# A change to a kernel

A Trainium2 kernel in Tile. Each change is traced through the code before it is run; then its result is given, and at the end why.

## The inputs

From the reference program:

~~~python
D_MODEL = 1024
BATCH = 1
SEQ = 1024
DEPTH = 1
CHUNK = 64
HEAD_DIM = 64
RWKV_WIDTH = D_MODEL // 2
RWKV_HEADS = RWKV_WIDTH // HEAD_DIM
SC_WIDTH = D_MODEL // 4
SC_KERNEL = 3
CF_WIDTH = D_MODEL // 4
CF_KERNEL = 31
MIX_WIDTH = RWKV_WIDTH + SC_WIDTH + CF_WIDTH
IN_WIDTH = 3 * RWKV_WIDTH + 3 * SC_WIDTH + 2 * CF_WIDTH
DECAY_RANK = 64
ICLR_RANK = 64
GATE_RANK = 128
FFN_HIDDEN = ((8 * D_MODEL + 3 * 256 - 1) // (3 * 256)) * 256
NORM_EPS = 1e-6
LN_EPS = 1e-5
GN_EPS = 64e-5
kernel_name = "hymba_rwkv7_shortconv_conformer_trunk"
_drawn_inputs = setup_inputs
def setup_inputs(seed: int = 0) -> dict:
    key = jax.random.key(seed)
    ks = iter(jax.random.split(key, 40))
    nrm = lambda shape, s: jax.random.normal(next(ks), shape, jnp.float32) * s
    unif = lambda shape: jax.random.uniform(next(ks), shape, jnp.float32)
    L = DEPTH
    return {
        "x": nrm((BATCH, SEQ, D_MODEL), 1.0),
        "w_in": nrm((L, D_MODEL, IN_WIDTH), D_MODEL ** -0.5),
        "mu_rkv": unif((L, 3 * RWKV_WIDTH)),
        "mu_wag": unif((L, 3, D_MODEL)),
        "w0": nrm((L, RWKV_WIDTH), 0.5),
        "w1": nrm((L, D_MODEL, DECAY_RANK), D_MODEL ** -0.5),
        "w2": nrm((L, DECAY_RANK, RWKV_WIDTH), 0.5 * DECAY_RANK ** -0.5),
        "a0": nrm((L, RWKV_WIDTH), 0.5),
        "a1": nrm((L, D_MODEL, ICLR_RANK), D_MODEL ** -0.5),
        "a2": nrm((L, ICLR_RANK, RWKV_WIDTH), 0.5 * ICLR_RANK ** -0.5),
        "g1": nrm((L, D_MODEL, GATE_RANK), D_MODEL ** -0.5),
        "g2": nrm((L, GATE_RANK, RWKV_WIDTH), GATE_RANK ** -0.5),
        "k_k": 0.85 + nrm((L, RWKV_WIDTH), 0.05),
        "k_a": 1.0 + nrm((L, RWKV_WIDTH), 0.05),
        "r_k": nrm((L, RWKV_HEADS, HEAD_DIM), 0.1),
        "lnx_g": 1.0 + nrm((L, RWKV_WIDTH), 0.05),
        "lnx_b": nrm((L, RWKV_WIDTH), 0.01),
        "sc_conv_w": nrm((L, SC_KERNEL, SC_WIDTH), SC_KERNEL ** -0.5),
        "cf_conv_w": nrm((L, CF_KERNEL, CF_WIDTH), CF_KERNEL ** -0.5),
        "cf_conv_b": nrm((L, CF_WIDTH), 0.01),
        "cf_ln_g": 1.0 + nrm((L, CF_WIDTH), 0.05),
        "cf_ln_b": nrm((L, CF_WIDTH), 0.01),
        "w_o": nrm((L, MIX_WIDTH, D_MODEL), MIX_WIDTH ** -0.5),
        "w_gate": nrm((L, D_MODEL, FFN_HIDDEN), D_MODEL ** -0.5),
        "w_up": nrm((L, D_MODEL, FFN_HIDDEN), D_MODEL ** -0.5),
        "w_down": nrm((L, FFN_HIDDEN, D_MODEL), FFN_HIDDEN ** -0.5),
        "pre_mix_g": 1.0 + nrm((L, D_MODEL), 0.05),
        "post_mix_g": 1.0 + nrm((L, D_MODEL), 0.05),
        "pre_ffn_g": 1.0 + nrm((L, D_MODEL), 0.05),
        "post_ffn_g": 1.0 + nrm((L, D_MODEL), 0.05),
    }
def setup_inputs(seed=0):
    import zlib
    import numpy as np
    out = dict(_drawn_inputs(seed))
    spreads = {}
    factors = {'k_k': 64.0,
     'lnx_b': 21.553,
     'cf_conv_b': 7.924,
     'cf_ln_g': 2.705,
     'cf_ln_b': 22.234,
     'w1': 3.142,
     'w2': 3.128,
     'k_a': 3.255,
     'lnx_g': 4.107}
    for name, (base, spread) in spreads.items():
        noise = np.random.default_rng([zlib.crc32(name.encode()), seed]).standard_normal(out[name].shape)
        drawn = base * np.exp(spread * noise) if base else spread * noise
        out[name] = __import__('jax').numpy.asarray(drawn.astype(out[name].dtype))
    for name, factor in factors.items():
        out[name] = (out[name] * factor).astype(out[name].dtype)
    return out
~~~

## The kernel

This version passes the check below. Parts that the changes do not touch are left out, as marked.

~~~python
import math
from contextlib import ExitStack, nullcontext
import concourse.bass as bass
import concourse.tile as tile
from concourse import mybir
from concourse._compat import with_exitstack
F32 = mybir.dt.float32
F32R = mybir.dt.float32r
AF = mybir.ActivationFunctionType
ALU = mybir.AluOpType
AX = mybir.AxisListType
PSUM = bass.MemoryType.PSUM
DRAM = bass.MemoryType.DRAM
T = 1024
D = 1024
H = 512
NH = T // H
KT = D // 128
HID = 2816
NHID = HID // 128
KAP = math.exp(-0.5)
C_ID, C_CEN, C_LN, C_MSTR, C_MINC, C_I64 = 0, 128, 256, 384, 448, 512
C_TT0, C_BIND, C_MSEL, C_RST = 576, 832, 834, 836
C_N = 1348
C_BONES = C_N
RATES = [1.45, 1.96, 1, 0.79, 1.01, 0.84, 0.65, 0.89, 1.45, 1.65]
WB = 4
DELAY = 3
PACE = 0.58
TAPS = 19
V_MU, V_A0, V_KK, V_KA, V_RK, V_LG, V_LB = 0, 12, 16, 20, 24, 28, 32
V_SC, V_CFW, V_CFB, V_CFG, V_CFLB, V_PRE, V_PREF, V_WAG, V_W0 = 36, 42, 104, 106, 108, 110, 118, 126, 150
V_N = 154
@with_exitstack
def tile_hymba_trunk(ctx, tc, x, w_in, vecs, w_l, w2, a2, g2, w_o, w_gate, w_up, w_down,
                     gains, consts, out):
    nc = tc.nc
    te, ve, sc, gp, sy = nc.tensor, nc.vector, nc.scalar, nc.gpsimd, nc.sync
    cp = ctx.enter_context(tc.tile_pool(name="const", bufs=1))
    dr = ctx.enter_context(tc.tile_pool(name="scratch", bufs=1, space=DRAM))
    tp = ctx.enter_context(tc.tile_pool(name="acts", bufs=2))
    wp = ctx.enter_context(tc.tile_pool(name="weights", bufs=2))
    mp = ctx.enter_context(tc.tile_pool(name="work", bufs=1))
    sp = ctx.enter_context(tc.tile_pool(name="small", bufs=3))
    pA = ctx.enter_context(tc.tile_pool(name="pA", bufs=2, space=PSUM))
    pB = ctx.enter_context(tc.tile_pool(name="pB", bufs=4, space=PSUM))
    pS = ctx.enter_context(tc.tile_pool(name="pS", bufs=1, space=PSUM))
    cst = cp.tile([128, C_N], F32, name="cst")
    vec = cp.tile([128, V_N], F32, name="vec")
    neg_half = cp.tile([128, 1], F32, name="neg_half")
    gp.memset(neg_half, -0.5)
    bones = cp.tile([128, 128], F32R, name="bones")
    ident = cst[:, C_ID:C_ID + 128]
    def v1(col):
        return vec[:, col:col + 1]
    RING = {"e": 4, "ez": 4, "ld": 4, "am": 3, "bv": 3, "sh": 2, "AR": 3, "Vtok": 3, "Lo": 2, "Atok": 2,
            "Td": 1, "ZA": 4, "AK": 2, "U": 1, "Tr": 1, "KB": 1, "Mg": 1, "yz": 1, "QM": 1, "Tc": 1, "tm": 1, "TT": 1, "hs": 1, "t2r": 1}
    def wt(name, tag, shape, dtype=F32):
        return mp.tile(shape, dtype, name=name, tag=tag, bufs=RING[tag])
    ycat = dr.tile([D, T], F32, name="ycat")
    x1d = dr.tile([T, D], F32, name="x1d")
    mixd = [[[dr.tile([128, H], F32, name=f"mix{g}_{p}_{h}") for h in range(NH)] for p in range(4)] for g in range(6)]
    def split(raw, hi, lo):
        sc.copy(hi, raw)
        ve.tensor_tensor(out=lo, in0=raw, in1=hi.bitcast(F32), op=ALU.subtract)
    def wsplit(raw, shape):
        hi = wp.tile(shape, F32R, name="whi", tag="whi", bufs=WB)
        lo = wp.tile(shape, F32R, name="wlo", tag="wlo", bufs=WB)
        split(raw, hi, lo)
        return hi, lo
    def weight(src, ahead=True):
        parts = []
        with tc.high_priority() if ahead else nullcontext():
            for q in range(2):
                raw = wp.tile([128, 4, 128], F32, name="wraw", tag="wraw", bufs=3)
                sy.dma_start(out=raw, in_=src[:, 4 * q:4 * q + 4, :])
                parts.append(wsplit(raw, [128, 4, 128]))
        return parts
    def mm_unit(ps, w, act, stop=True):
        for k in range(KT):
            hi, lo = w[k // 4]
            mm3(ps, hi[:, k % 4, :], lo[:, k % 4, :], act[:, 0, k, :], act[:, 1, k, :], k == 0, stop and k == KT - 1)
            yield 0.65
    def mm3(ps, lhi, llo, rhi, rlo, start, stop):
        te.matmul(ps, lhsT=lhi, rhs=rhi, start=start, stop=False)
        te.matmul(ps, lhsT=lhi, rhs=rlo, start=False, stop=False)
        te.matmul(ps, lhsT=llo, rhs=rhi, start=False, stop=stop)
    def rsqrt_rows(pool, ssq, n, name, eng=ve):
        var = pool.tile([128, 1], F32, name=name + "v", tag="rsv")
        eng.tensor_scalar(out=var, in0=ssq, scalar1=1.0 / n, scalar2=1e-6, op0=ALU.mult, op1=ALU.add)
        rs = pool.tile([128, 1], F32, name=name + "r", tag="rsr")
        gp.tensor_tensor(out=rs, in0=var, in1=neg_half, op=ALU.pow)
        return rs
    def transpose_split(rows, gcol, hi, lo):
        for k in range(KT):
            pt = pB.tile([128, H], F32, name="pt", tag="b")
            for j in range(4):
                te.transpose(pt[:, j * 128:(j + 1) * 128], rows[j][:, k * 128:(k + 1) * 128], ident)
            sc.activation(hi[:, k, :], pt, AF.Copy, scale=v1(gcol + k))
            ve.scalar_tensor_tensor(out=lo[:, k, :], in0=pt, scalar=v1(gcol + k), in1=hi[:, k, :].bitcast(F32),
                                    op0=ALU.mult, op1=ALU.subtract)
    hT = []
    rows = []
    def load_x(j):
        xt = wt("xt", "ZA" if j < 4 else ("KB", "Mg", "QM", "AR")[j - 4], [128, D])
        sy.dma_start(out=xt, in_=x[j * 128:(j + 1) * 128, :])
        rows.append(xt)
    def norm_half(h):
        for xt in rows[4 * h:4 * h + 4]:
            junk = wt("junk", "yz", [128, D])
            ssq = sp.tile([128, 1], F32, name="ssq", tag="ssq")
            sc.activation(junk, xt, AF.Square, accum_out=ssq)
            rs = rsqrt_rows(sp, ssq, D, "xn")
            ve.tensor_scalar(out=xt, in0=xt, scalar1=rs, scalar2=None, op0=ALU.mult)
        hh = tp.tile([128, 2, KT, H], F32R, name="hT", tag="T")
        transpose_split(rows[4 * h:4 * h + 4], V_PRE, hh[:, 0], hh[:, 1])
        hT.append(hh)
# ... lines 118 to 122 left out
    braw = mp.tile([128, 128], F32, name="braw", tag="e", bufs=RING["e"])
    sy.dma_start(out=braw, in_=consts[:, C_BONES:C_BONES + 128])
    sc.copy(bones, braw)
    def head_sums(src, name):
        hi = wt("hs", "hs", [128, H], F32R)
        lo = wt("hs", "ld", [128, H], F32R)
        sc.copy(hi, src)
        gp.tensor_tensor(out=lo, in0=src, in1=hi.bitcast(F32), op=ALU.subtract)
        ps = pb(name)
        te.matmul(ps, lhsT=bones, rhs=hi, start=True, stop=False)
        te.matmul(ps, lhsT=bones, rhs=lo, start=False, stop=True)
        return ps
    def t2(name, tag="e", w=H):
        return wt(name, tag, [128, w])
    def pb(name):
        return pB.tile([128, H], F32, name=name, tag="b")
    omu = mp.tile([128, 12], F32, name="omu")
    ve.tensor_scalar(out=omu, in0=vec[:, V_MU:V_MU + 12], scalar1=-1.0, scalar2=1.0, op0=ALU.mult, op1=ALU.add)
    oka = mp.tile([128, 4], F32, name="oka")
    ve.tensor_scalar(out=oka, in0=vec[:, V_KA:V_KA + 4], scalar1=-1.0, scalar2=1.0, op0=ALU.mult, op1=ALU.add)
    def unit(w, h, name, box):
        ps = pA.tile([128, H], F32, name=name, tag="a")
        yield from mm_unit(ps, w, hT[h])
        box.append(ps)
    def shift_tile(name, prev, n, tag="sh"):
        t = t2(name, tag, H + n)
        if prev is None:
            gp.memset(t[:, 0:n], 0.0)
        else:
            gp.tensor_copy(out=t[:, 0:n], in_=prev[:, H:H + n])
        return t
    def row_rstd(sqs, rhs, nrhs, scale, eps, name, tag="e"):
        pn = pB.tile([128, 4, nrhs], F32, name=name + "p", tag="b")
# ... lines 156 to 159 left out
        va = sp.tile([128, 4, nrhs], F32, name=name + "v", tag="va")
        ve.tensor_scalar(out=va, in0=pn, scalar1=scale, scalar2=eps, op0=ALU.mult, op1=ALU.add)
        rs = sp.tile([128, 4, nrhs], F32, name=name + "r", tag="rs")
        gp.tensor_tensor(out=rs, in0=va, in1=neg_half.unsqueeze(2).to_broadcast([128, 4, nrhs]), op=ALU.pow)
        rx = t2(name + "x", tag)
        gp.tensor_copy(out=rx.rearrange("p (j q c) -> p j q c", j=4, q=nrhs),
                       in_=rs.unsqueeze(3).to_broadcast([128, 4, nrhs, 128 // nrhs]))
        return rx
    def bcast_rows(rx, name):
        pr = pb(name)
        for j in range(4):
            te.transpose(pr[:, j * 128:(j + 1) * 128], rx[:, j * 128:(j + 1) * 128], ident)
        return pr
    cfa = [[None, None], [None, None]]
    def cf_group(i):
# ... lines 175 to 186 left out
        for h in range(NH):
# ... lines 188 to 198 left out
            u = mp.tile([128, H + 30], F32, name="cfu", tag=("ZA", "AR")[i], bufs=RING[("ZA", "AR")[i]])
# ... lines 200 to 205 left out
    def cf_taps(i, h, u):
        acc = t2("cfa", ("Vtok", "bv")[i])
        ve.tensor_scalar(out=acc, in0=u[:, 0:H], scalar1=v1(V_CFW + i * 31), scalar2=v1(V_CFB + i),
                         op0=ALU.mult, op1=ALU.add)
        for q in range(1, 31):
            ve.scalar_tensor_tensor(out=acc, in0=u[:, q:q + H], scalar=v1(V_CFW + i * 31 + q), in1=acc,
                                    op0=ALU.mult, op1=ALU.add)
            yield
        cfa[i][h] = acc
    taps = []
    pace = [0.0]
    def tap():
        pace[0] += PACE
        while pace[0] >= 1 and taps:
            pace[0] -= 1
            if next(taps[0], 1) is not None:
                taps.pop(0)
    def rest_taps():
        while taps:
            tap()
            yield 0
    def cf_units():
        for i in range(2):
            yield from cf_group(i)
    def cf_norms():
        rx = []
        for h in range(NH):
            rx.append(cf_center(h))
            for _ in range(3):
                yield 1.0
        for h in range(NH):
            cf_norm(h, rx[h])
            yield 2.0
    def cf_center(h):
        pm = pb("cfm")
        for i in range(2):
            te.matmul(pm, lhsT=cst[:, C_LN:C_LN + 128], rhs=cfa[i][h], start=(i == 0), stop=(i == 1))
        sqs = []
        for i in range(2):
            xc = cfa[i][h]
            ve.tensor_tensor(out=xc, in0=xc, in1=pm, op=ALU.subtract)
            sq = t2("cfq")
            sc.activation(sq, xc, AF.Square)
            sqs.append(sq)
        return row_rstd(sqs, cst[:, C_LN:C_LN + 2], 2, 1.0, 1e-5, "cfr", tag="am")
    def cf_norm(h, rx):
        pr = bcast_rows(rx, "cfb")
        for i in range(2):
            xc = cfa[i][h]
            ve.tensor_tensor(out=xc, in0=xc, in1=pr, op=ALU.mult)
            z = t2("cfz")
            sc.activation(z, xc, AF.Identity, scale=v1(V_CFG + i), bias=v1(V_CFLB + i))
            s = t2("cfg")
            sc.activation(s, xc, AF.Sigmoid, scale=v1(V_CFG + i), bias=v1(V_CFLB + i))
            gp.tensor_tensor(out=z, in0=z, in1=s, op=ALU.mult)
            sy.dma_start(out=ycat[768 + i * 128:896 + i * 128, h * H:(h + 1) * H], in_=z)
    later = []
    def lora_out(h, pairs):
        for q in range(4):
            for st, zz, g, bias in pairs:
                po = pb("po")
                for i in range(2):
                    te.matmul(po, lhsT=st[:, q * 128:(q + 1) * 128], rhs=zz[:, i, :], start=i == 0, stop=i == 1)
                o = t2("lo", "ez")
                sc.activation(o, po, AF.Sigmoid, bias=v1(bias + q))
                sc.dma_start(out=mixd[g][q][h], in_=o)
                yield
    def stack_w(src, rtag, tag):
        raw = wt("l2r", rtag, [128, 512])
        sy.dma_start(out=raw[0:64, :], in_=src)
        sy.dma_start(out=raw[64:128, :], in_=src)
        st = wt("l2s", tag, [128, 512], F32R)
        sc.copy(st, raw)
        ve.tensor_tensor(out=st[64:128, :], in0=raw[64:128, :], in1=st[64:128, :].bitcast(F32), op=ALU.subtract)
        return st
    def stack_z(src, rows, tag):
        zz = wt("zz", tag, [128, 2, H], F32R)
        for o in (rows, slice(64 - rows.start, 128 - rows.start)):
            sc.copy(zz[o, 0, :], src)
        for o in (slice(0, 64), slice(64, 128)):
            ve.tensor_tensor(out=zz[o, 1, :], in0=src, in1=zz[rows, 0, :].bitcast(F32), op=ALU.subtract)
        return zz
    def lora(j):
# ... lines 289 to 303 left out
        for src in (wb, wa):
            with tc.high_priority():
                ws = [wsplit(src[:, 4 * q:4 * q + 4, :], [128, 4, 128]) for q in range(2)]
            for h in range(NH):
# ... lines 308 to 316 left out
                if j == 0:
                    zz_a = stack_z(z[64:128, :], slice(64, 128), ("KB", "Mg")[h])
                    sc.activation(z[0:64, :], z[0:64, :], AF.Tanh)
                    zz_w = stack_z(z[0:64, :], slice(0, 64), "ZA")
                    later.append(lora_out(h, [(st_w, zz_w, 5, V_W0), (st_a, zz_a, 3, V_A0)]))
                else:
                    sc.activation(z, z, AF.Sigmoid)
                    g2s = wt("g2s", "e", [128, 512])
                    sy.dma_start(out=g2s, in_=g2)
                    for p in range(4):
                        pg = pb("pg")
                        te.matmul(pg, lhsT=g2s[:, p * 128:(p + 1) * 128], rhs=z, start=True, stop=True)
                        o = t2("go", "ez")
                        sc.copy(o, pg)
                        sc.dma_start(out=mixd[4][p][h], in_=o)
    def rkv_units(p):
        for g in (1, 0, 2):
            w = weight(w_in[g * 4 + p])
            prev = None
            col = g * 4 + p
            for h in range(NH):
# ... lines 338 to 340 left out
                prev = raw
                sc.copy(raw[:, 1:H + 1], box[0])
                t = t2("pm", "am")
                sc.activation(t, box[0], AF.Copy, scale=omu[:, col:col + 1])
                m = t2("m", "am")
                ve.scalar_tensor_tensor(out=m, in0=raw[:, 0:H], scalar=v1(V_MU + col), in1=t,
# ... lines 347 to 349 left out
    def sc_units(i):
        cv = []
        w = weight(w_in[14 + i])
        for h in range(NH):
            box = []
            yield from unit(w, h, "psc", box)
            cc = t2("scc", "am")
            sc.copy(cc, box[0])
            cv.append(cc)
        w = weight(w_in[16 + i])
        u = None
        for h in range(NH):
            box = []
# ... lines 363 to 366 left out
            wc = V_SC + i * 3
            ve.tensor_scalar(out=acc, in0=u[:, 0:H], scalar1=v1(wc), scalar2=None, op0=ALU.mult)
            for q in (1, 2):
                ve.scalar_tensor_tensor(out=acc, in0=u[:, q:q + H], scalar=v1(wc + q), in1=acc,
                                        op0=ALU.mult, op1=ALU.add)
        w = weight(w_in[12 + i])
        for h in range(NH):
            box = []
            yield from unit(w, h, "psb", box)
            ve.tensor_tensor(out=cv[h], in0=box[0], in1=cv[h], op=ALU.mult)
            sy.dma_start(out=ycat[512 + i * 128:640 + i * 128, h * H:(h + 1) * H], in_=cv[h])
    state = {}
    hs = [slice(0, 64), slice(64, 128)]
    mstr = cst[:, C_MSTR:C_MSTR + 64].unsqueeze(1).to_broadcast([128, 4, 64])
    minc = cst[:, C_MINC:C_MINC + 64].unsqueeze(1).to_broadcast([128, 4, 64])
    def tt4(j):
        return slice(j * 128, (j + 1) * 128)
    def c64(t):
        return t.rearrange("p (c t) -> p c t", t=64)
    class Unit:
        def __init__(self, p, h):
            self.p, self.h = p, h
            self.pc = slice(p * 128, (p + 1) * 128)
        def ld(self, name, src, tag="ld"):
            t = t2(name, tag)
            sy.dma_start(out=t, in_=src)
            return t
        def s0(self):
            p, h = self.p, self.h
            self.sg = self.ld("sg", mixd[5][p][h])
            self.k = self.ld("k", mixd[1][p][h])
            self.a = self.ld("a", mixd[3][p][h])
            self.r = self.ld("r", mixd[0][p][h])
            self.v = self.ld("v", mixd[2][p][h])
        def s1(self):
            p, h = self.p, self.h
            sg, k, a, r, v = self.sg, self.k, self.a, self.r, self.v
            AR = self.AR = wt("AR", "AR", [128, 2, H])
            cum = t2("cum")
            ve.tensor_tensor_scan(out=cum, data0=cst[:, C_RST:C_RST + H], data1=sg, initial=0.0, op0=ALU.mult, op1=ALU.add)
            sq = t2("sq")
            sc.activation(sq, k, AF.Square, scale=v1(V_KK + p))
            E = self.E = sp.tile([128, 8, 65], F32, name="E", tag="E", bufs=1)
            gp.memset(E[:, :, 0:1], 1.0)
            sc.activation(E[:, :, 1:65], c64(cum), AF.Exp, scale=-KAP)
            En = t2("En")
            sc.activation(En, cum, AF.Exp, scale=KAP)
            yield 2.0
            pn = pb("pkn")[:, 0:8].rearrange("p (a b) -> p a b", b=2)
            for q in range(4):
                te.matmul(pn[:, q, :], lhsT=sq[:, tt4(q)], rhs=cst[:, C_BIND:C_BIND + 2], start=True, stop=True)
            rho = self.rho = sp.tile([128, 4, 2], F32, name="rho", tag="rho")
            ve.tensor_scalar(out=rho, in0=pn, scalar1=1e-24, scalar2=-1.0, op0=ALU.max, op1=ALU.mult)
            ve.reciprocal(out=rho, in_=rho)
            t1 = t2("t1")
            sc.activation(t1, a, AF.Identity, scale=v1(V_KA + p), bias=oka[:, p:p + 1])
            ka = t2("ka")
            gp.tensor_tensor(out=ka, in0=k, in1=a, op=ALU.mult)
            kp = t1
            gp.tensor_tensor(out=kp, in0=k, in1=t1, op=ALU.mult)
            ve.scalar_tensor_tensor(out=c64(AR[:, 0, :]), in0=c64(k), scalar=v1(V_KK + p), in1=E[:, :, 0:64],
                                    op0=ALU.mult, op1=ALU.mult)
            ve.tensor_tensor(out=c64(AR[:, 1, :]), in0=c64(r), in1=E[:, :, 1:65], op=ALU.mult)
            yield 2.0
            KB = self.KB = wt("KB", "KB", [128, 2, H])
            ve.scalar_tensor_tensor(out=KB[:, 1, :], in0=ka, scalar=v1(V_KK + p), in1=En, op0=ALU.mult, op1=ALU.mult)
            ve.tensor_tensor(out=KB[:, 0, :], in0=kp, in1=En, op=ALU.mult)
            bn = t2("bn")
            ve.scalar_tensor_tensor(out=bn, in0=r, scalar=v1(V_RK + p), in1=kp, op0=ALU.mult, op1=ALU.mult)
            Pc = self.Pc = sp.tile([128, 8], F32, name="Pc", tag="Pc")
            gp.tensor_copy(out=Pc, in_=E[:, :, 64])
            mr = self.mr = wt("mr", "e", [128, 2, 4, 64])
            for jh in range(2):
                gp.tensor_tensor(out=mr[:, jh], in0=minc, in1=rho[:, :, jh].unsqueeze(2).to_broadcast([128, 4, 64]),
                                 op=ALU.mult)
            yield 3.0
# ... lines 443 to 445 left out
            Vtok = self.Vtok = wt("Vtok", "Vtok", [128, 4, 2, 64])
            pt = pb("ptv")
            for q in range(4):
                te.matmul(pt[:, tt4(q)], lhsT=v[:, tt4(q)], rhs=cst[:, C_CEN:C_CEN + 128], start=True, stop=True)
            sc.copy(Vtok.rearrange("p a b c -> p (a b c)"), pt)
            yield 1.0
        def s2(self):
            AR, KB, mr = self.AR, self.KB, self.mr
            rho = [self.rho[:, :, jh].unsqueeze(2).to_broadcast([128, 4, 64]) for jh in range(2)]
            def scores(name, lhs, rhs, n):
                pss = [pb(name), pb(name)]
                for c in range(8):
                    for jh in range(2):
                        te.matmul(pss[jh][hs[c % 2], (c // 2) * n:(c // 2 + 1) * n], lhsT=lhs[hs[jh], c * 64:(c + 1) * 64],
                                  rhs=rhs[hs[jh], :, c * 64:(c + 1) * 64], start=True, stop=True)
                return [ps[:, 0:4 * n].rearrange("p (a b) -> p a b", a=4) for ps in pss]
            AB = self.AB = wt("AB", "Lo", [128, 2, 4, 64])
            ZA = self.ZA = [wt("ZA", "ZA", [128, 4, 2, 128]) for _ in range(2)]
            for jh, ps in enumerate(scores("pab", KB[:, 1, :], AR, 128)):
                ve.tensor_tensor(out=AB[:, jh], in0=ps[:, :, 0:64], in1=rho[jh], op=ALU.mult)
                ve.tensor_tensor(out=ZA[jh][:, :, 0, 0:64], in0=ps[:, :, 64:128], in1=mr[:, jh], op=ALU.mult)
            yield 0
            Ac = wt("Ac", "U", [128, 8, 32])
            ABn = AB.rearrange("p j c s -> p (j c) s")
            gp.tensor_scalar(out=Ac, in0=ABn[:, :, 0:32], scalar1=cst[:, C_MSEL:C_MSEL + 1], scalar2=None, op0=ALU.mult)
            ve.scalar_tensor_tensor(out=Ac, in0=ABn[:, :, 32:64], scalar=cst[:, C_MSEL + 1:C_MSEL + 2], in1=Ac,
                                    op0=ALU.mult, op1=ALU.add)
            Mg = self.Mg = wt("Mg", "Mg", [128, 32, 32])
            ve.transpose(out=Mg, in_=Ac.rearrange("p n t -> p t n").unsqueeze(3).to_broadcast([128, 32, 8, 4]))
            gp.memset(Mg.rearrange("p t s -> p (t s)")[:, 0:1024:33], 1.0)
            yield 0
            AK = self.AK = wt("AK", "AK", [128, 2, 4, 64])
            for jh, ps in enumerate(scores("pak", AR[:, 0, :], KB[:, 0:1, :], 64)):
                ve.tensor_tensor(out=AK[:, jh], in0=ps, in1=mstr, op=ALU.mult)
            for jh, ps in enumerate(scores("prk", KB[:, 0, :], AR[:, 1:2, :], 64)):
                ve.tensor_tensor(out=ZA[jh][:, :, 1, 0:64], in0=ps, in1=minc, op=ALU.mult)
            yield 0
            Atok = self.Atok = wt("Atok", "Atok", [128, 4, 2, 64])
            pt = pb("pta")
            for q in range(4):
                te.transpose(pt[:, tt4(q)], AR[:, 0, tt4(q)], ident)
            sc.copy(Atok.rearrange("p a b c -> p (a b c)"), pt)
            for z, src in ((0, 1), (1, 0)):
                pt = pb("ptz")
                for q in range(4):
                    te.transpose(pt[:, tt4(q)], KB[:, src, tt4(q)], ident)
                pv = pt.rearrange("p (a b c) -> p a b c", a=4, b=2)
                for jh in range(2):
                    if z:
                        sc.copy(ZA[jh][:, :, z, 64:128], pv[:, :, jh, :])
                    else:
                        ve.tensor_tensor(out=ZA[jh][:, :, z, 64:128], in0=pv[:, :, jh, :], in1=rho[jh], op=ALU.mult)
            yield 0
        def s3(self):
            Mg = self.Mg
            TT = wt("TT", "TT", [128, 8, 32])
            ve.tensor_copy(out=TT.rearrange("p a b -> p (a b)"), in_=cst[:, C_TT0:C_TT0 + 256])
            tm = wt("tm", "tm", [128, 8, 32])
            for t in range(1, 32):
                ni = t // 4 + 1
                ve.tensor_tensor(out=tm[:, 0:ni, 0:t + 1], in0=TT[:, 0:ni, 0:t + 1],
                                 in1=Mg[:, t, 0:t + 1].unsqueeze(1).to_broadcast([128, ni, t + 1]), op=ALU.mult)
                ve.tensor_reduce(out=TT[:, 0:ni, t:t + 1], in_=tm[:, 0:ni, 0:t + 1], axis=AX.X, op=ALU.add)
                if t % 2 == 0:
                    yield 0
            Tc = self.Tc = wt("Tc", "Tc", [128, 8, 32])
            ve.transpose(out=Tc.rearrange("p n (i q) -> p i n q", q=4), in_=TT.rearrange("p a b -> p (a b)"))
            Tr = self.Tr = wt("Tr", "Tr", [128, 8, 32])
            ve.transpose(out=Tr.rearrange("p a b -> p (a b)"), in_=Tc.rearrange("p a b -> p (a b)"))
            Td = self.Td = wt("Td", "Td", [128, 2, 4, 64])
            gp.tensor_tensor(out=Td.rearrange("p j c (b s) -> p (j c) b s", b=2),
                             in0=Tc.unsqueeze(2).to_broadcast([128, 8, 2, 32]),
                             in1=cst[:, C_MSEL:C_MSEL + 2].unsqueeze(1).unsqueeze(3).to_broadcast([128, 8, 2, 32]),
                             op=ALU.mult)
            yield 0
        def apply(self, lhs, rhs, name):
            res = []
            for jh in range(2):
                ps = pb(name)
                for c in range(8):
                    te.matmul(ps[hs[c % 2], (c // 2) * 128:(c // 2 + 1) * 128],
                              lhsT=lhs(jh, c // 2, hs[c % 2]), rhs=rhs(jh, c // 2, hs[c % 2]), start=True, stop=True)
                res.append(ps.rearrange("p (a b) -> p a b", a=4))
            return res
        def s4(self):
            Td, Tc, Tr, ZA, AB, AK = self.Td, self.Tc, self.Tr, self.ZA, self.AB, self.AK
            Atok, Vtok = self.Atok, self.Vtok
            U = wt("U", "U", [128, 8, 32])
            top = [slice(0, 32), slice(64, 96)]
            bot = [slice(32, 64), slice(96, 128)]
            def blocks(name, lhs, rhs, dst):
                ps = pb(name)[:, 0:256].rearrange("p (n s) -> p n s", n=8)
                for n in range(8):
                    for c2 in range(2):
                        te.matmul(ps[bot[c2], n, :], lhsT=lhs(n, c2), rhs=rhs(n, c2), start=True, stop=True)
                for c2 in range(2):
                    sc.copy(dst(bot[c2]), ps[bot[c2]])
            blocks("plu", lambda n, c2: AB[top[c2], n // 4, n % 4, 32:64], lambda n, c2: Tc[top[c2], n, :],
                   lambda s: U[s])
            yield 0.6
            blocks("ptu", lambda n, c2: Tr[bot[c2], n, :], lambda n, c2: U[bot[c2], n, :],
                   lambda s: Td[s].rearrange("p j c s -> p (j c) s")[:, :, 0:32])
            yield 0.6
            Z = wt("Z", "yz", [128, 2, 4, 128])
            for jh, ps in enumerate(self.apply(lambda j, c, s: Td[s, j, c, :], lambda j, c, s: ZA[j][s, c, 0, :], "pz")):
                sc.copy(Z[:, jh], ps)
            yield 1.3
            for jh, ps in enumerate(self.apply(lambda j, c, s: AK[s, j, c, :],
                                               lambda j, c, s: Z[s, j, c, :], "ppk")):
                ve.tensor_tensor(out=ZA[jh][:, :, 1, :], in0=ps, in1=ZA[jh][:, :, 1, :], op=ALU.add)
            yield 0.6
            self.cb = []
            for c2 in range(2):
                ps = pS.tile([128, 2, 4, 64], F32, name="pny", tag=f"c{c2}")
                self.cb.append(ps)
                for q in range(4):
                    for jh in range(2):
                        te.matmul(ps[hs[jh], 0, q, :], lhsT=ZA[jh][hs[c2], q, 1, 64:128], rhs=Vtok[hs[c2], q, jh, :],
                                  start=q == 0, stop=True, skip_group_check=True)
                        te.matmul(ps[hs[jh], 1, q, :], lhsT=Vtok[hs[c2], q, jh, :], rhs=ZA[jh][hs[c2], q, 1, 0:64],
                                  start=False, stop=True, skip_group_check=True)
            yield 1.3
            QM = self.QM = wt("QM", "QM", [128, 2, 4, 2, 64])
            i64 = cst[:, C_I64:C_I64 + 64].unsqueeze(1).to_broadcast([128, 4, 64])
            rt = self.AR[:, 1, :].rearrange("p (a b c) -> p a b c", a=4, b=2)
            pss = [pb("pqm"), pb("pqm")]
            for q in range(4):
                for jh in range(2):
                    for c2 in range(2):
                        te.matmul(pss[c2][hs[jh], tt4(q)], lhsT=Atok[hs[c2], q, jh, :], rhs=Z[hs[c2], jh, q, :],
                                  start=True, stop=True)
            for c2 in range(2):
                pv = pss[c2].rearrange("p (a b c) -> p a b c", a=4, b=2)
                ve.tensor_tensor(out=QM[:, c2, :, 0, :], in0=pv[:, :, 0, :], in1=rt[:, :, c2, :], op=ALU.add)
                ve.tensor_tensor(out=QM[:, c2, :, 1, :], in0=pv[:, :, 1, :], in1=i64, op=ALU.add)
            yield 1.3
            yield 1.3
        def s6(self):
            p, h, QM, Pc, cb = self.p, self.h, self.QM, self.Pc, self.cb
            if h == 0:
                S = sp.tile([128, 64], F32, name="S", tag="S", bufs=3)
                gp.memset(S, 0.0)
            else:
                S = state[p]
            def readout(c, S):
                for jh in range(2):
                    te.matmul(cb[c % 2][hs[jh], 1, c // 2, :], lhsT=S[hs[jh], :], rhs=QM[hs[jh], c % 2, c // 2, 0, :],
                              start=False, stop=True, skip_group_check=True)
            for c in range(8):
                ps = cb[c % 2][:, 0, c // 2, :]
                for jh in range(2):
                    te.matmul(ps[hs[jh], :], lhsT=QM[hs[jh], c % 2, c // 2, 1, :], rhs=S[hs[jh], :],
                              start=False, stop=True, skip_group_check=True)
                Sn = sp.tile([128, 64], F32, name="S", tag="S", bufs=3)
                sc.activation(Sn, ps, AF.Copy, scale=Pc[:, c:c + 1])
                if c:
                    readout(c - 1, Sp)
                Sp, S = S, Sn
                yield 0.65
            readout(7, Sp)
            state[p] = S
            y = t2("y", "ez")
            for c2 in range(2):
                ve.tensor_copy(out=y.rearrange("p (a b c) -> p a b c", a=4, b=2)[:, :, c2, :], in_=cb[c2][:, 1])
            g = self.ld("g", mixd[4][p][h], "ez")
            sq2 = t2("sq2", "ez")
            sc.activation(sq2, y, AF.Square)
            yield 1.3
            self.y, self.g = y, g
            self.rx = row_rstd([sq2], cst[:, C_BIND:C_BIND + 2], 2, 1.0 / 64, 64e-5, "gn", tag="ez")
        def s7(self):
            p, h, y, g = self.p, self.h, self.y, self.g
            prs = bcast_rows(self.rx, "prs")
            ve.tensor_tensor(out=y, in0=y, in1=prs, op=ALU.mult)
            ve.scalar_tensor_tensor(out=y, in0=y, scalar=v1(V_LG + p), in1=self.bv, op0=ALU.mult, op1=ALU.add)
            ve.scalar_tensor_tensor(out=y, in0=y, scalar=v1(V_LB + p), in1=g, op0=ALU.add, op1=ALU.mult)
            sy.dma_start(out=ycat[self.pc, h * H:(h + 1) * H], in_=y)
            yield 0
    gain = []
    def load_gain(i, tag):
        g = wt("gain", tag, [128, D])
        gp.dma_start(out=g, in_=gains[i:i + 1, :].to_broadcast([128, D]))
        gain.append(g)
    KORD = [4, 5, 6, 7, 0, 1, 2, 3]
    yT = []
    ready = set()
    def load_y(h, ks):
        if len(yT) == h:
            yT.append(tp.tile([128, 2, KT, H], F32R, name="yT", tag="T"))
        for k in ks:
            raw = wp.tile([128, H], F32, name="wraw", tag="wraw", bufs=3)
            sy.dma_start(out=raw, in_=ycat[k * 128:(k + 1) * 128, h * H:(h + 1) * H])
            split(raw, yT[h][:, 0, k, :], yT[h][:, 1, k, :])
            ready.add((h, k))
            yield 0.3
    WO = [("ld", "ld")] * 2 + [("e", "e")] * 2 + [("am", "am"), ("am", "bv"), ("bv", "Vtok"), ("Vtok", "AK"),
          ("Lo", "AK"), ("Atok", "Td"), ("AR",), ("Vtok", "Lo"), ("Atok", "bv"), ("sh", "sh"), (), ("KB",)]
    wo = {}
    def load_wo(dh):
        for k in KORD:
            raw = wp.tile([128, H], F32, name="wraw", tag="wraw", bufs=3)
# ... lines 647 to 650 left out
            elif len(tg) == 1:
                hl = wt("wohl", tg[0], [128, 2, H], F32R)
                hi, lo = hl[:, 0, :], hl[:, 1, :]
                split(raw, hi, lo)
            else:
                hi = wt("wohi", tg[0], [128, H], F32R)
                lo = wt("wolo", tg[1], [128, H], F32R)
# ... lines 658 to 662 left out
    def out_rows(h, js):
        for j in js:
            t0 = h * H + j * 128
            pms = []
            x1 = wt("x1", "AR", [128, D])
            ssq = sp.tile([128, 2], F32, name="ssm", tag="ssm")
            pp, tg = ((pA, "a"), (pB, "b"))[j % 2]
            for dh in range(2):
                pm = pp.tile([128, H], F32, name="pmx", tag=tg)
                ds = slice(dh * H, (dh + 1) * H)
                for k in KORD:
                    assert (h, k) in ready
# ... lines 675 to 679 left out
            ss = sp.tile([128, 1], F32, name="ss1", tag="ss1")
# ... lines 681 to 691 left out
            ss2 = sp.tile([128, 1], F32, name="ss2", tag="ss2")
# ... lines 693 to 698 left out
    def pt_rows(h, k):
        pt = pB.tile([128, H], F32, name="pt", tag="b")
        for j in range(4):
            te.transpose(pt[:, j * 128:(j + 1) * 128], rows2[h][j][:, k * 128:(k + 1) * 128], ident)
        return pt
    def scaled_split(pt, k, hi, lo):
        sc.activation(hi, pt, AF.Copy, scale=v1(V_PREF + k))
        ve.scalar_tensor_tensor(out=lo, in0=pt, scalar=v1(V_PREF + k), in1=hi.bitcast(F32),
                                op0=ALU.mult, op1=ALU.subtract)
    def big(names):
        hh = tp.tile([128, 2, 4, 2, H], F32R, name="h2" + names[0], tag="T")
        for n, name in enumerate(names):
            h2[name] = [hh[:, n, k] for k in range(4)]
    def out_T0():
        big(("B11", "B21"))
        for k in range(KT):
            pt = pt_rows(0, k)
            hl = h2[("B11", "B21")[k // 4]][k % 4]
            scaled_split(pt, k, hl[:, 0], hl[:, 1])
            if k < 4:
                r = wt("r11", "ez", [128, H])
                sc.activation(r, pt, AF.Copy, scale=v1(V_PREF + k))
                r11.append(r)
    t2r = wt("t2r", "t2r", [128, 4, H])
    def row_T(j):
# ... lines 724 to 726 left out
        for half in range(2):
            pt = pB.tile([128, 4, 128], F32, name="pt", tag="b")
# ... lines 729 to 761 left out
    def out_T4():
        h2["T4"] = []
        for k in range(4):
            hl = wt("h2T4", "ZA", [128, 2, H], F32R)
            h2["T4"].append((hl[:, 0], hl[:, 1]))
            t = t2r[:, k]
            hi, lo = halves("B21", k)
            ve.tensor_tensor(out=t, in0=hi.bitcast(F32), in1=t, op=ALU.subtract)
            ve.tensor_tensor(out=t, in0=t, in1=lo.bitcast(F32), op=ALU.add)
            split(t, hl[:, 0], hl[:, 1])
    def halves(name, k):
        hl = h2[name][k]
        return hl if isinstance(hl, tuple) else (hl[:, 0], hl[:, 1])
    def out_load():
        load_gain(0, "Mg")
        yield from load_y(0, KORD[:-1])
        yield from load_wo(0)
    def drain(g):
        for _ in g:
            pass
    done = [0]
    def filler_gen():
        yield from lora(1)
        for p in range(1, 4):
            yield from rkv_units(p)
            done[0] = p
        for i in range(2):
            yield from sc_units(i)
# ... lines 790 to 792 left out
    def fill(x):
        debt[0] += x * rate[0]
        while debt[0] > 0:
            c = next(filler, None)
            if c is None:
                debt[0] = 0.0
                return
            debt[0] -= c
    def need_rkv(p):
        while done[0] < p and next(filler, None) is not None:
            pass
    def weave(*gens):
        live = list(gens)
        while live:
            for g in list(live):
                c = next(g, None)
                if c is None:
                    live.remove(g)
                elif c:
                    fill(c)
    def drain_taps(g):
        for _ in g:
            tap()
    def chain(*gens):
        for g in gens:
            yield from g
# ... lines 819 to 821 left out
    for n, _ in enumerate(rkv_units(0)):
# ... lines 823 to 856 left out
    fd = {(q, p): dr.tile([128, H], F32, name=f"fd{q}_{p}") for q in (1, 2, 4) for p in range(NHID // 2)}
    fsd = [dr.tile([128, 4, H], F32, name=f"fs{p}") for p in range(NHID // 2)]
    RAWS = ["wraw"] * 3 + ["ld"] * 4 + ["Td"]
    SUMS = ["Vtok"] * 3 + ["Atok"] * 2
    rawn, sumn, yn = [0], [0], [0]
    def raw_tile(shape):
        tag = RAWS[rawn[0] % len(RAWS)]
        rawn[0] += 1
        if tag == "wraw":
            return wp.tile(shape, F32, name="wraw", tag="wraw", bufs=3)
        return wt("wraw", tag, shape)
    RHS = {1: "B11", 2: "B21", 3: "B22", 4: "T4", 5: "T1", 6: "T2", 7: "T3"}
    class Gemm:
        def __init__(self, src, p, gate):
            self.src, self.p, self.gate, self.raw, self.done = src, p, gate, {}, {}
        def piece(self, name):
            if name not in self.raw:
                r = raw_tile([128, 4, 128])
                b, k = int(name[0]) - 1, int(name[1]) - 1
                sy.dma_start(out=r, in_=self.src[2 * self.p + b][:, 4 * k:4 * k + 4, :])
                self.raw[name] = r
            return self.raw[name]
        def sum(self, x, y, op):
            tag = SUMS[sumn[0] % len(SUMS)]
            sumn[0] += 1
            t = wt("wsum", tag, [128, 4, 128])
            gp.tensor_tensor(out=t, in0=x, in1=y, op=op)
            return t
# ... lines 885 to 901 left out
        def product(self, q):
            with tc.high_priority():
                hi, lo = self.weights(q)
            if q == 1:
                self.X = pB.tile([128, H], F32, name="px", tag="b")
            elif q == 5:
                self.Z = pA.tile([128, H], F32, name="pz", tag="a")
            elif q == 2:
                self.Y = pS.tile([128, H], F32, name="py", tag=f"c{yn[0] % 2}")
# ... lines 911 to 959 left out
    NP = NHID // 2
# ... lines 961 to 981 left out
    XT = ["AK"] * 2 + ["Lo"] * 2 + ["Atok"] * 2
    PQ = [1, 5, 6, 3, 7, 2, 4]
    steps = [(q, p) for q in PQ for p in range(NP)]
    tres = {}
    def f_raw(q, p):
        raw = raw_tile([128, H])
        sy.dma_start(out=raw, in_=fd[q, p] if q in (1, 2, 4) else fsd[p][:, {5: 0, 6: 1, 7: 2, 3: 3}[q]])
        return raw
    def d_raw(p, j, dh):
        raw = raw_tile([128, H])
        r0 = (2 * p + j) * 128
        sy.dma_start(out=raw, in_=w_down[r0:r0 + 128, dh * H:(dh + 1) * H])
        return raw
# ... lines 995 to 1014 left out
        ve.tensor_tensor(out=x, in0=a, in1=b, op=ALU.subtract)
        return x
    def down_block(block):
        ob = tp.tile([128, 4, 2, 2, H], F32R, name="ob", tag="T")
        with tc.high_priority():
            for n, (q, p) in enumerate(block):
                split(f_raw(q, p), ob[:, n, 0, 0], ob[:, n, 0, 1])
                split(d_operand(q, p), ob[:, n, 1, 0], ob[:, n, 1, 1])
        return ob
    def down_mm(q, p, ob, n, t):
        f, w = ob[:, n, 0], ob[:, n, 1]
        ts = slice(t * 128, (t + 1) * 128)
        ps = (Z if q in (5, 3, 2) else X)[t]
        st, en = q in (1, 5, 2) and p == 0, p == NP - 1
        te.matmul(ps, lhsT=f[:, 0, ts], rhs=w[:, 0], start=st, stop=False, skip_group_check=True)
        te.matmul(ps, lhsT=f[:, 0, ts], rhs=w[:, 1], start=False, stop=False, skip_group_check=True)
        te.matmul(ps, lhsT=f[:, 1, ts], rhs=w[:, 0], start=False, stop=en, skip_group_check=True)
    X, Z = [], []
    kept = {}
    KEPT = {1: ["e"] * 4, 5: ["ez"] * 4, 6: ["am"] * 3 + ["hs"]}
    ssq = {}
    def square(i, dh, src):
        if i not in ssq:
            ssq[i] = sp.tile([128, 2], F32, name="ssf", tag=f"ssf{i}", bufs=1)
        junk = wt("junk", "Vtok", [128, H])
        sc.activation(junk, src, AF.Square, accum_out=ssq[i][:, dh:dh + 1])
    def scaled(a, dh, eng):
        eng.tensor_tensor(out=a, in0=a, in1=gain[1][:, dh * H:(dh + 1) * H], op=ALU.mult)
    def row_scale(i):
        xts = []
        for dh in range(2):
            xt = wt("xt", XT[(2 * i + dh) % len(XT)], [128, H])
            sy.dma_start(out=xt, in_=x1d[i * 128:(i + 1) * 128, dh * H:(dh + 1) * H])
            xts.append(xt)
        ss = sp.tile([128, 1], F32, name="ss1", tag="ss1")
        gp.tensor_tensor(out=ss, in0=ssq[i][:, 0:1], in1=ssq[i][:, 1:2], op=ALU.add)
        return xts, rsqrt_rows(sp, ss, D, "fo", gp)
    def row_out(i, cs, xts, rs):
        for dh in range(2):
            a = cs[dh]
            ve.scalar_tensor_tensor(out=a, in0=a, scalar=rs, in1=xts[dh], op0=ALU.mult, op1=ALU.add)
            sy.dma_start(out=out[i * 128:(i + 1) * 128, dh * H:(dh + 1) * H], in_=a)
# ... lines 1057 to 1083 left out
    for bn, size in enumerate(sizes):
# ... lines 1085 to 1093 left out
        for n, (q, p) in enumerate(block):
            if p == 0 and q == 1:
                X += [pB.tile([128, H], F32, name="pdx", tag="b") for t in range(4)]
            elif p == 0 and q == 5:
                Z += [pA.tile([128, H], F32, name="pdz", tag="a") for t in range(2)]
                Z += [pS.tile([128, H], F32, name="pdz", tag=f"c{t}") for t in range(2)]
# ... lines 1100 to 1123 left out
def kernel(**inputs):
# ... lines 1125 to 1130 left out
    def cols(a):
        a = np.asarray(a).reshape(-1, a.shape[-1] // 128, 128)
        return a.transpose(2, 0, 1).reshape(128, -1)
    def colblocks(w):
        n = w.shape[1] // 128
        return np.ascontiguousarray(w.reshape(KT, 128, n, 128).transpose(2, 1, 0, 3))
# ... lines 1137 to 1153 left out
    for name, a in feeds:
        a = np.ascontiguousarray(a)
        arrays[f"in_{name}"] = a
        args.append(nc.dram_tensor(f"in_{name}", a.shape, _mybir.dt.from_np(a.dtype), kind="ExternalInput").ap())
    args.append(nc.dram_tensor("out_0", (T, D), F32, kind="ExternalOutput").ap())
# ... lines 1159 to 1163 left out
~~~

## The check

Each version is built for the chip and then run in the instruction-level simulator with its race detector on. The run must end, and the outputs must be finite and agree with the reference within bounds. A version can fail by a data race, a semaphore race, a deadlock, NaN or inf, wrong values, a read of memory that it has not written, or a refusal by the build. The simulator fills memory that was never written with NaN and refuses most reads of bytes that still belong to an earlier tile. Tile gives a tile its slot at its first write; tiles of one tag take their slots in the order in which the code first writes them, while other ready work may be reordered; a deadlock over slots is found when the kernel is built. The race detector takes semaphore waits and drains, with what follows from them, as order. Queue order serves between TensorE's matmuls and transposes, except in the row-tile case below; on another engine it does not order a compute instruction's write after an earlier compute instruction's read, whatever the distance. It also counts as data races, when nothing orders them, two engines on one PSUM bank and 32-partition quadrant, reads included; two matmuls from different row tiles of one tiling mode into one bank and quadrant; and two Pool instructions in which different Q7 cores both read or both write the same 16 partitions, the cores being counted from each operand's start partition. A wait on an engine's compute instruction covers its earlier compute instructions. Most reads of SBUF or PSUM bytes last written under another tensor's name are refused, padding included.

## Change 1, to the kernel above

~~~diff
--- before.py
+++ after.py
@@ -376,8 +376,14 @@
             ve.tensor_tensor(out=cv[h], in0=box[0], in1=cv[h], op=ALU.mult)
             sy.dma_start(out=ycat[512 + i * 128:640 + i * 128, h * H:(h + 1) * H], in_=cv[h])
     state = {}
+    rw = wt("rw", "t2r", [128, 4 * H])
+    BD = rw[:, 0:1024].rearrange("p (c m) -> p c m", c=8)
+    SH = rw[:, 1024:2048].rearrange("p (u c v) -> p u c v", u=2, c=8)
+    S0 = sp.tile([128, 64], F32, name="S0", tag="S", bufs=1)
+    gp.memset(BD, 0.0)
+    gp.memset(S0, 0.0)
     hs = [slice(0, 64), slice(64, 128)]
-    mstr = cst[:, C_MSTR:C_MSTR + 64].unsqueeze(1).to_broadcast([128, 4, 64])
+    mstr8 = cst[:, C_MSTR:C_MSTR + 64].unsqueeze(1).to_broadcast([128, 8, 64])
     minc = cst[:, C_MINC:C_MINC + 64].unsqueeze(1).to_broadcast([128, 4, 64])
     def tt4(j):
         return slice(j * 128, (j + 1) * 128)
@@ -453,31 +459,32 @@
             AR, KB, mr = self.AR, self.KB, self.mr
             rho = [self.rho[:, :, jh].unsqueeze(2).to_broadcast([128, 4, 64]) for jh in range(2)]
             def scores(name, lhs, rhs, n):
-                pss = [pb(name), pb(name)]
+                banks = [pb(name) for _ in range(n // 64)]
+                pss = [banks[jh * n // 128][:, jh * (128 - n) * 4:jh * (128 - n) * 4 + 4 * n] for jh in range(2)]
                 for c in range(8):
                     for jh in range(2):
                         te.matmul(pss[jh][hs[c % 2], (c // 2) * n:(c // 2 + 1) * n], lhsT=lhs[hs[jh], c * 64:(c + 1) * 64],
                                   rhs=rhs[hs[jh], :, c * 64:(c + 1) * 64], start=True, stop=True)
-                return [ps[:, 0:4 * n].rearrange("p (a b) -> p a b", a=4) for ps in pss]
+                return [ps.rearrange("p (a b) -> p a b", a=4) for ps in pss], banks[0]
             AB = self.AB = wt("AB", "Lo", [128, 2, 4, 64])
             ZA = self.ZA = [wt("ZA", "ZA", [128, 4, 2, 128]) for _ in range(2)]
-            for jh, ps in enumerate(scores("pab", KB[:, 1, :], AR, 128)):
+            for jh, ps in enumerate(scores("pab", KB[:, 1, :], AR, 128)[0]):
                 ve.tensor_tensor(out=AB[:, jh], in0=ps[:, :, 0:64], in1=rho[jh], op=ALU.mult)
                 ve.tensor_tensor(out=ZA[jh][:, :, 0, 0:64], in0=ps[:, :, 64:128], in1=mr[:, jh], op=ALU.mult)
             yield 0
             Ac = wt("Ac", "U", [128, 8, 32])
             ABn = AB.rearrange("p j c s -> p (j c) s")
-            gp.tensor_scalar(out=Ac, in0=ABn[:, :, 0:32], scalar1=cst[:, C_MSEL:C_MSEL + 1], scalar2=None, op0=ALU.mult)
-            ve.scalar_tensor_tensor(out=Ac, in0=ABn[:, :, 32:64], scalar=cst[:, C_MSEL + 1:C_MSEL + 2], in1=Ac,
-                                    op0=ALU.mult, op1=ALU.add)
+            for s, o in ((slice(0, 32), 0), (slice(64, 96), 0), (slice(32, 64), 32), (slice(96, 128), 32)):
+                sc.copy(Ac[s], ABn[s, :, o:o + 32])
             Mg = self.Mg = wt("Mg", "Mg", [128, 32, 32])
             ve.transpose(out=Mg, in_=Ac.rearrange("p n t -> p t n").unsqueeze(3).to_broadcast([128, 32, 8, 4]))
             gp.memset(Mg.rearrange("p t s -> p (t s)")[:, 0:1024:33], 1.0)
             yield 0
             AK = self.AK = wt("AK", "AK", [128, 2, 4, 64])
-            for jh, ps in enumerate(scores("pak", AR[:, 0, :], KB[:, 0:1, :], 64)):
-                ve.tensor_tensor(out=AK[:, jh], in0=ps, in1=mstr, op=ALU.mult)
-            for jh, ps in enumerate(scores("prk", KB[:, 0, :], AR[:, 1:2, :], 64)):
+            pak = scores("pak", AR[:, 0, :], KB[:, 0:1, :], 64)[1]
+            ve.tensor_tensor(out=AK.rearrange("p j c s -> p (j c) s"), in0=pak.rearrange("p (a b) -> p a b", a=8), in1=mstr8,
+                             op=ALU.mult)
+            for jh, ps in enumerate(scores("prk", KB[:, 0, :], AR[:, 1:2, :], 64)[0]):
                 ve.tensor_tensor(out=ZA[jh][:, :, 1, 0:64], in0=ps, in1=minc, op=ALU.mult)
             yield 0
             Atok = self.Atok = wt("Atok", "Atok", [128, 4, 2, 64])
@@ -499,7 +506,7 @@
         def s3(self):
             Mg = self.Mg
             TT = wt("TT", "TT", [128, 8, 32])
-            ve.tensor_copy(out=TT.rearrange("p a b -> p (a b)"), in_=cst[:, C_TT0:C_TT0 + 256])
+            sc.copy(TT.rearrange("p a b -> p (a b)"), cst[:, C_TT0:C_TT0 + 256])
             tm = wt("tm", "tm", [128, 8, 32])
             for t in range(1, 32):
                 ni = t // 4 + 1
@@ -565,7 +572,8 @@
                         te.matmul(ps[hs[jh], 1, q, :], lhsT=Vtok[hs[c2], q, jh, :], rhs=ZA[jh][hs[c2], q, 1, 0:64],
                                   start=False, stop=True, skip_group_check=True)
             yield 1.3
-            QM = self.QM = wt("QM", "QM", [128, 2, 4, 2, 64])
+            QM = self.QM = wt("QM", "QM", [128, 2, 4, 64])
+            Qd = BD.rearrange("p (q c) m -> p c q m", c=2)
             i64 = cst[:, C_I64:C_I64 + 64].unsqueeze(1).to_broadcast([128, 4, 64])
             rt = self.AR[:, 1, :].rearrange("p (a b c) -> p a b c", a=4, b=2)
             pss = [pb("pqm"), pb("pqm")]
@@ -576,37 +584,28 @@
                                   start=True, stop=True)
             for c2 in range(2):
                 pv = pss[c2].rearrange("p (a b c) -> p a b c", a=4, b=2)
-                ve.tensor_tensor(out=QM[:, c2, :, 0, :], in0=pv[:, :, 0, :], in1=rt[:, :, c2, :], op=ALU.add)
-                ve.tensor_tensor(out=QM[:, c2, :, 1, :], in0=pv[:, :, 1, :], in1=i64, op=ALU.add)
+                for jh in range(2):
+                    ve.tensor_tensor(out=Qd[hs[jh], c2, :, hs[jh]], in0=pv[hs[jh], :, 1, :], in1=i64[hs[jh]], op=ALU.add)
+                ve.tensor_tensor(out=QM[:, c2], in0=pv[:, :, 0, :], in1=rt[:, :, c2, :], op=ALU.add)
             yield 1.3
             yield 1.3
         def s6(self):
             p, h, QM, Pc, cb = self.p, self.h, self.QM, self.Pc, self.cb
-            if h == 0:
-                S = sp.tile([128, 64], F32, name="S", tag="S", bufs=3)
-                gp.memset(S, 0.0)
-            else:
-                S = state[p]
-            def readout(c, S):
-                for jh in range(2):
-                    te.matmul(cb[c % 2][hs[jh], 1, c // 2, :], lhsT=S[hs[jh], :], rhs=QM[hs[jh], c % 2, c // 2, 0, :],
-                              start=False, stop=True, skip_group_check=True)
+            Ss = [state[p] if h else S0]
             for c in range(8):
                 ps = cb[c % 2][:, 0, c // 2, :]
+                te.matmul(ps, lhsT=BD[:, c, :], rhs=Ss[c], start=False, stop=True, skip_group_check=True)
+                Ss.append(SH[:, h, c])
+                sc.activation(Ss[-1], ps, AF.Copy, scale=Pc[:, c:c + 1])
+                yield 0.65
+            for c in range(8):
                 for jh in range(2):
-                    te.matmul(ps[hs[jh], :], lhsT=QM[hs[jh], c % 2, c // 2, 1, :], rhs=S[hs[jh], :],
+                    te.matmul(cb[c % 2][hs[jh], 1, c // 2, :], lhsT=Ss[c][hs[jh], :], rhs=QM[hs[jh], c % 2, c // 2, :],
                               start=False, stop=True, skip_group_check=True)
-                Sn = sp.tile([128, 64], F32, name="S", tag="S", bufs=3)
-                sc.activation(Sn, ps, AF.Copy, scale=Pc[:, c:c + 1])
-                if c:
-                    readout(c - 1, Sp)
-                Sp, S = S, Sn
-                yield 0.65
-            readout(7, Sp)
-            state[p] = S
+            state[p] = Ss[-1]
             y = t2("y", "ez")
             for c2 in range(2):
-                ve.tensor_copy(out=y.rearrange("p (a b c) -> p a b c", a=4, b=2)[:, :, c2, :], in_=cb[c2][:, 1])
+                sc.copy(y.rearrange("p (a b c) -> p a b c", a=4, b=2)[:, :, c2, :], cb[c2][:, 1])
             g = self.ld("g", mixd[4][p][h], "ez")
             sq2 = t2("sq2", "ez")
             sc.activation(sq2, y, AF.Square)
~~~

### Trace

1. The diff, hunk by hunk.
- Hunk 1: new tile `rw` [128, 2048] on tag "t2r" (bufs 1), viewed as `BD` (columns 0:1024) and `SH` (columns 1024:2048); new `S0` on tag "S" with bufs 1; two GpSimd memsets; `mstr` becomes `mstr8`.
- Hunk 2: `scores` takes `n // 64` tiles of tag "b" in pB and slices them per `jh`; `Ac` is filled by four ScalarE copies; `AK` is written by one VectorE op.
- Hunk 3: the `TT` copy moves to ScalarE.
- Hunk 4: `QM` shrinks to [128, 2, 4, 64]; the identity-added half goes to diagonal blocks of `BD` through `Qd`.
- Hunk 5: `s6` does one 128-row matmul per chunk, keeps states in `SH`, does all readouts afterwards; the `y` copy moves to ScalarE.

2. Hunk 1, shapes. `SH = rw[:, 1024:2048].rearrange("p (u c v) -> p u c v", u=2, c=8)` gives v = 1024 / 16 = 64, so `SH[:, h, c]` is [128, 64]. `BD` gives m = 128. `rw` holds 2048 fp32 per partition, 8 KiB, equal to `t2r` [128, 4, 512], so the tag does not grow. Tag "S" drops from 3 slots to 1. Does the single "t2r" slot deadlock? `rw` is first written by the memset and last read in the final `s6`; `t2r` is first written in the FFN preparation, apparently in `row_T`, whose lines are left out. On the printed lines it follows the RWKV stage in code order, so no cycle shows.

3. Hunk 2, n = 128 ("pab"). `banks` has 2 tiles. jh = 0: `banks[0][:, 0:512]`. jh = 1: `banks[128 // 128]` = `banks[1]`, start `1 * 0 * 4` = 0, columns 0:512. Each `jh` owns a tile, and two live tiles never share a bank, so the two row tiles stay apart.

4. Hunk 2, n = 64 ("pak", "prk"). `banks` has `64 // 64` = 1 tile. jh = 0: `banks[0][:, 0:256]`. jh = 1: index `64 // 128` = 0, start `1 * 64 * 4` = 256, so `banks[0][:, 256:512]`. Both heads now write one bank. The matmul is `te.matmul(pss[jh][hs[c % 2], ...], lhsT=lhs[hs[jh], c * 64:(c + 1) * 64], rhs=rhs[hs[jh], :, ...])`. The Trainium skill, TensorE page, states that the row of the tile position follows the start partition of the operands and the column follows the output's start partition.
- c = 0, jh = 0: operands on partitions 0:64, row tile 0; output partitions 0:64, columns 0:64.
- c = 0, jh = 1: operands on 64:128, row tile 64; output partitions 0:64, columns 256:320.
- c = 3: outputs on partitions 64:128, columns 64:128 and 320:384, again row tiles 0 and 64.
- c = 7: outputs on 64:128, columns 192:256 and 448:512, the same pairing.

All are K = 64, M = 64, one tiling mode.

5. Does anything order the pair at c = 0? The two matmuls are adjacent in the loop, write disjoint columns, and neither reads what the other writes. No instruction of another engine lies between them, and Tile gives two TensorE instructions queue order only. The check excepts row tiles from queue order and counts two matmuls from different row tiles into one bank and quadrant as a race. The Trainium skill, PSUM page, states that different row tiles cannot access one bank at the same time and that software must synchronise them. Quadrants 0 and 1 of the "pak" bank take both writes unordered: a data race, in the first `s2`, on every schedule. "prk" repeats it.

6. Is the layout of `pak` right apart from that? `pak.rearrange("p (a b) -> p a b", a=8)` puts index jh * 4 + c // 2 at columns 64 * index, matching `AK` as "(j c)". Each matmul has `start=True, stop=True`; clearing bits leaves data in place. All 512 columns on 128 partitions are written. One PSUM input, one SBUF input: legal.

7. The `Ac` copies. `sc.copy(Ac[s], ABn[s, :, o:o + 32])` covers partitions 0:32, 64:96, 32:64 and 96:128, so all of `Ac` is written before `ve.transpose` reads it. Input and output start on the same quadrant boundary. Equality with the old masked sum needs the two C_MSEL columns to be 1 on the top and bottom halves; `_constants` is left out. The `top`/`bot` slices in `s4` agree with that reading. The removed block held no explicit waits.

8. Hunk 3. `TT` is written by ScalarE from `cst` and then read by VectorE; Tile tracks that read-after-write. Closed by the dependency on `TT`.

9. Hunk 4. `Qd` index: `BD` chunk = 2q + c2, and `s6` reads `BD[:, c, :]` with q = c // 2, c2 = c % 2, matching the old `QM[.., c % 2, c // 2, 1, :]`. `Qd[hs[jh], c2, :, hs[jh]]` is [64, 4, 64]. The off-diagonal blocks are zero from `gp.memset(BD, 0.0)` and never rewritten, so the 128-row matmul equals the two former per-head products. If `s4` of the next unit were traced before `s6` of this one finished, `BD` would be overwritten; the weave order is left out (lines 823 to 856), so this stays undecided.

10. Hunk 5, state chain. c = 0, h = 0: rhs `S0`, zeroed; ScalarE writes `SH[:, 0, 0]`. c = 4 reads `SH[:, 0, 3]`. c = 7 writes `SH[:, 0, 7]` = `state[p]`. With h = 1 the writes go to `SH[:, 1, :]`, leaving the carried state intact, provided (p, 1) runs before (p + 1, 0); that order is also in left-out lines. Every `SH` slice is written before it is read. Accumulation with `start=False` finds bits set by the `s4` matmuls on columns 0:512 of all quadrants.

11. Readouts. jh = 0 uses row tile 0 and writes partitions 0:64; jh = 1 uses row tile 64 and writes 64:128: one bank, different quadrants, so that pair is outside the rule. Against the `s4` writes from row tile `hs[c2]` into the same quadrants, the readouts at c ≥ 1 wait on ScalarE's `SH` write, which waited on a later matmul. The c = 0 readout writes the bank that the activation at c = 6 read, so Tile's bank tracking makes it wait on ScalarE too. The `y` copies on ScalarE read PSUM legally and wait on the readouts.

12. Weighing. No printed line points to a build refusal: space does not grow, and the operands are legal. The row-tile conflict of step 5 is certain, independent of schedule, and is met in the first `s2`, before any use of `BD` or `SH`. The ordering questions in steps 9 and 10 are only possible and come later. The forecast is a data race on the shared "pak" bank.

Verdict before the run: it fails with a data race (chance of passing: 4 in 100).

### Result

The version failed with a data race.

~~~text
PsumBankConflict: PSUM bank conflict (core 0): PE WRITE(pak_1390) and the earlier PE WRITE(pak_1390) both use PSUM bank 5, partitions 0-31, and nothing orders them: the earlier instruction is PE instruction #609 and engine PE is only synchronized with PE instructions through #582. PSUM collision: two Tensor Engine matmuls from different row tiles (stationary operands at SBUF partitions 0 and 64, tiling mode 64x64) write the same PSUM bank quadrant (partitions 0-63 and 0-63) without ordering. The PE array runs different row tiles of one tiling mode concurrently; on trn2 this is NRT error 1004 (PSUM_COLLISION) at 4 or more fp32 columns per matmul and silently wrong sums at 1-2 columns.
Prior Instruction I-1391 :  PE Matmult wait:S[DVE_49]>=183 out=[dt.float32@pak_1390_set:[[512, 64], [1, 64]]] in=[dt.float32@KB_1289_set:[[1024, 64], [1, 64]], dt.float32@AR_1217_set:[[1024, 64], [1, 64]]] start_tensor_calc=True stop_tensor_calc=True tile_size=(64, 64) tile_position=(0, 0) 
Current Instruction I-1392 :  PE Matmult out=[dt.float32@pak_1390_set+256:[[512, 64], [1, 64]]] in=[dt.float32@KB_1289_set+65536:[[1024, 64], [1, 64]], dt.float32@AR_1217_set+65536:[[1024, 64], [1, 64]]] start_tensor_calc=True stop_tensor_calc=True tile_size=(64, 64) tile_position=(64, 0) 
~~~

## Trying a fix

Steps 4 and 5 found it: I-1391 and I-1392 are the c = 0 pair of `pak_1390`, positions (0, 0) and (64, 0), writing bank 5, with +256 for jh = 1. "prk" repeats the slip. Each `jh` needs its own bank, so `AK` needs two reads.

~~~diff
--- before.py
+++ after.py
@@ -384,5 +384,5 @@
     gp.memset(S0, 0.0)
     hs = [slice(0, 64), slice(64, 128)]
-    mstr8 = cst[:, C_MSTR:C_MSTR + 64].unsqueeze(1).to_broadcast([128, 8, 64])
+    mstr = cst[:, C_MSTR:C_MSTR + 64].unsqueeze(1).to_broadcast([128, 4, 64])
     minc = cst[:, C_MINC:C_MINC + 64].unsqueeze(1).to_broadcast([128, 4, 64])
     def tt4(j):
@@ -460,14 +460,13 @@
             rho = [self.rho[:, :, jh].unsqueeze(2).to_broadcast([128, 4, 64]) for jh in range(2)]
             def scores(name, lhs, rhs, n):
-                banks = [pb(name) for _ in range(n // 64)]
-                pss = [banks[jh * n // 128][:, jh * (128 - n) * 4:jh * (128 - n) * 4 + 4 * n] for jh in range(2)]
+                pss = [pb(name), pb(name)]
                 for c in range(8):
                     for jh in range(2):
                         te.matmul(pss[jh][hs[c % 2], (c // 2) * n:(c // 2 + 1) * n], lhsT=lhs[hs[jh], c * 64:(c + 1) * 64],
                                   rhs=rhs[hs[jh], :, c * 64:(c + 1) * 64], start=True, stop=True)
-                return [ps.rearrange("p (a b) -> p a b", a=4) for ps in pss], banks[0]
+                return [ps[:, 0:4 * n].rearrange("p (a b) -> p a b", a=4) for ps in pss]
             AB = self.AB = wt("AB", "Lo", [128, 2, 4, 64])
             ZA = self.ZA = [wt("ZA", "ZA", [128, 4, 2, 128]) for _ in range(2)]
-            for jh, ps in enumerate(scores("pab", KB[:, 1, :], AR, 128)[0]):
+            for jh, ps in enumerate(scores("pab", KB[:, 1, :], AR, 128)):
                 ve.tensor_tensor(out=AB[:, jh], in0=ps[:, :, 0:64], in1=rho[jh], op=ALU.mult)
                 ve.tensor_tensor(out=ZA[jh][:, :, 0, 0:64], in0=ps[:, :, 64:128], in1=mr[:, jh], op=ALU.mult)
@@ -482,8 +481,7 @@
             yield 0
             AK = self.AK = wt("AK", "AK", [128, 2, 4, 64])
-            pak = scores("pak", AR[:, 0, :], KB[:, 0:1, :], 64)[1]
-            ve.tensor_tensor(out=AK.rearrange("p j c s -> p (j c) s"), in0=pak.rearrange("p (a b) -> p a b", a=8), in1=mstr8,
-                             op=ALU.mult)
-            for jh, ps in enumerate(scores("prk", KB[:, 0, :], AR[:, 1:2, :], 64)[0]):
+            for jh, ps in enumerate(scores("pak", AR[:, 0, :], KB[:, 0:1, :], 64)):
+                ve.tensor_tensor(out=AK[:, jh], in0=ps, in1=mstr, op=ALU.mult)
+            for jh, ps in enumerate(scores("prk", KB[:, 0, :], AR[:, 1:2, :], 64)):
                 ve.tensor_tensor(out=ZA[jh][:, :, 1, 0:64], in0=ps, in1=minc, op=ALU.mult)
             yield 0
~~~

Each bank of "pak" and "prk" now takes matmuls from one row tile only, as in the passing kernel, within the four "b" slots. The block-diagonal `BD`, the `SH` states, the late readouts and the ScalarE copies stay. They had not run when the first fault stopped the check. The old single "QM" slot suggests that `s6` precedes the next unit's `s4`, which also suits `BD`; the order of `rw` and `t2r` remains the main risk, though a small one. Chance of passing: 87 in 100.

The patched version passed the check.

The run confirms separate banks per head for "pak" and "prk"; the patched version was not run on a chip. It cures the fault without added waits and gives up the merged `AK` op and the saved PSUM tile. "They had not run" is too broad: the `BD` memset and `Ac` copies precede "pak" in the code. The forecast on the unit order guessed at left-out lines. No hunk was tested alone.

## Why change 1 failed

The deciding rule stands in the message and in the Trainium skill, page "PSUM — Partial Sum Buffer": different row tiles must not access one bank at the same time, and software has to keep them apart. The passing kernel held the same matmul line, protected by `pss = [pb(name), pb(name)]`. A chip would be harmed too: that page records the collision error for matmuls of this width, 64 columns.

The trace in hindsight. Steps 4 and 5 decided it, and they hold. Steps 2, 7, 9 and 10 rested on left-out lines (`row_T`, `_constants`, the weave order). The patched version keeps those parts of the change and passes, so in the simulator it settles those doubts: the shared "t2r" slot, the `Ac` copies, the `BD` overwrite and the `SH` order, along with the readouts of step 11. The same conflict in "prk" was not reported by the run; the patched version lacks it. The merged `AK` layout of step 6 was not run to a result.

To carry over. When a change packs two PSUM tiles into one bank, list each matmul's operand start partition and output partitions. Two row tiles of one tiling mode writing the same bank and quadrant need separate banks, or a wait or an explicit drain between them, even on disjoint columns.
